# A change to a kernel

A Trainium2 kernel in raw Bass. Each change is traced through the code before it is run; then its result is given, and at the end why.

## The inputs

From the reference program:

~~~python
D_MODEL = 1024
BATCH = 1
SEQ = 512
DEPTH = 1
EPS = 1e-6
POOL_WINDOWS = (2, 4, 8, 16)
POOL_GROUPS = 4
POOL_WIDTH = D_MODEL // 2
POOL_GROUP_DIM = POOL_WIDTH // POOL_GROUPS
DN_HEADS = 8
DN_HEAD_DIM = 128
DN_WIDTH = DN_HEADS * DN_HEAD_DIM
CONV_WIDTH = 4
CHUNK = 64
PEER_HEADS = 8
N_KEYS = 128
N_EXPERTS = N_KEYS * N_KEYS
PEER_TOPK = 16
PEER_HALF = 128
PEER_QUERY_DIM = 2 * PEER_HALF
PEER_BLOCK = 64
SPLIT_POINTS = (
    POOL_WIDTH,
    POOL_WIDTH + 3 * DN_WIDTH,
    POOL_WIDTH + 4 * DN_WIDTH,
    POOL_WIDTH + 4 * DN_WIDTH + DN_HEADS,
    POOL_WIDTH + 4 * DN_WIDTH + 2 * DN_HEADS,
    POOL_WIDTH + 4 * DN_WIDTH + 2 * DN_HEADS + D_MODEL,
)
IN_COLS = POOL_WIDTH + 4 * DN_WIDTH + 2 * DN_HEADS + 2 * D_MODEL
HEAD_DIM = 64
NSA_HEADS = 8
NSA_KV_HEADS = 2
SWA_HEADS = 8
SWA_KV_HEADS = 2
CMP_BLOCK = 32
CMP_STRIDE = 16
CMP_HIDDEN = 256
SLC_BLOCK = 64
N_SELECT = 16
NSA_WINDOW = 512
SWA_WINDOW = 128
Q_BLOCK = 128
RMS_EPS = 1e-6
NEG = -1e30
def setup_inputs(seed=0):
    out = dict(first_inputs(seed))
    for name, value in second_inputs(seed + 1).items():
        if name != "x":
            out[name + "_2"] = value
    return out
def setup_inputs(seed=0):
    import zlib
    import numpy as np
    out = dict(_drawn_inputs(seed))
    spreads = {}
    factors = {'b_ada_2': 4.03, 'g_post_2': 2.67, 'pe_cmp_k_2': 64.0, 'pe_cmp_v_2': 8.0}
    for name, (base, spread) in spreads.items():
        noise = np.random.default_rng([zlib.crc32(name.encode()), seed]).standard_normal(out[name].shape)
        drawn = base * np.exp(spread * noise) if base else spread * noise
        out[name] = __import__('jax').numpy.asarray(drawn.astype(out[name].dtype))
    for name, factor in factors.items():
        out[name] = (out[name] * factor).astype(out[name].dtype)
    return out
~~~

## The kernel

This version passes the check below. Parts that the changes do not touch are left out, as marked.

~~~python
import numpy as np
import concourse.bass as bass
from concourse import mybir
from contextlib import ExitStack
D = 1024
S = 512
P = 128
KT = D // P
TT = S // P
HEADS = 8
HD = 128
TOPK = 16
# ... lines 13 to 16 left out
BLOCK_T = 64
NC_CMP = 31
NSA_SCALE = 0.125
# ... lines 20 to 46 left out
        self.sem, self.names = sem, names
    def done(self, rnd, name):
        return rnd * len(self.names) + self.names.index(name) + 1
def program(nc, x_in, stream, params_in, consts_in, keys_in, out):
# ... lines 51 to 54 left out
    with ExitStack() as ctx:
        def sb(name, cols, dt=f32):
            return ctx.enter_context(nc.sbuf_tensor(name, [P, cols], dt))
        def sem(name):
            return ctx.enter_context(nc.semaphore(name))
# ... lines 60 to 62 left out
        acts = sb("acts", 2 * KT * S)
# ... lines 64 to 68 left out
        work = sb("work", 31600)
        ps = ctx.enter_context(nc.psum_tensor("ps", [P, 8, 512], f32))
        def const(name):
            a, w = CONST[name]
            return consts[:, a:a + w]
        def param(name):
            a, w = PARAM[name]
            return params[:, a:a + w]
        ident, ones, upper, iota = (const(n) for n in ("ident", "ones", "upper", "iota"))
        def view(base, at, *dims):
            n = int(np.prod(dims))
            assert at + n <= base.shape[1], (at, dims)
            v = base[:, at:at + n]
            if len(dims) == 1:
                return v
            names = "abcd"[:len(dims)]
            return v.rearrange(f"p ({' '.join(names)}) -> p {' '.join(names)}", **dict(zip(names, dims)))
# ... lines 86 to 90 left out
        XT = view(acts, 0, KT, S)
        XN = view(acts, KT * S, KT, S)
# ... lines 93 to 107 left out
        zero_exp, zero_v, zero_w, rtok, RS16 = sm.take(8), sm.take(8), sm.take(8), sm.take(TT), sm.take(16)
# ... lines 109 to 111 left out
        XA = r1.take(4, 16 + S)
        pool_tmp = Region(work, SIDE - 2 * (16 + S)).take(2, 16 + S)
        RAW, CONV = r1.take(2, 3 + S), r1.take(2, S)
        class Slot:
            def __init__(self, region):
                t = region.take
                self.sq, self.ed, self.et, self.df = t(2, S), t(TT, HD), t(TT, HD), t(TT, HD)
# ... lines 119 to 122 left out
                self.gu = self.sq[:, 0, :].rearrange("p (c t) -> p c t", c=TT)
                self.x = self.sq[:, 1, :].rearrange("p (c t) -> p c t", c=TT)
        slots = [Slot(Region(acts)), Slot(Region(work, SIDE))]
        IN_HI = -(-r1.at // 8) * 8
        r2 = Region(work)
# ... lines 128 to 135 left out
        TR = Region(work, 31600 - 1536)
        I1T, I2T, GTT = TR.take(S), TR.take(S), TR.take(S)
        r3 = Region(work)
        ONE_A, ONE_B = r3.take(16, P), r3.take(16, P)
        GB = r3.take(2, EXPERTS_A, BLOCK_T)
        def split_at(name, base, at, *dims):
            t = nc.alloc_sbuf_tensor_at(name, [P, int(np.prod(dims))], mybir.dt.float32r, offset=base + 4 * at)
            return view(t, 0, *dims)
        UH, UL = split_at("up_hi", work_at, 0, GROUP, 1024), split_at("up_lo", work_at, 4096, GROUP, 1024)
        WH, WL = (split_at("act_hi", work_at, 8192, 2, GROUP, S), split_at("act_lo", work_at, 12288, 2, GROUP, S))
        GG = view(work, 16384, 2, 8, GROUP, BLOCK_T)
        XH, XL = split_at("x_hi", work_at, 20480, KT, S), split_at("x_lo", work_at, 24576, KT, S)
        GE = view(work, 28672, 2, S)
# ... lines 149 to 152 left out
        X_HI1, W_HI1 = split_at("xn_hi_1", acts_at, 0, KT, S), split_at("w_hi_1", work_at, IN_HI, 2, 1024)
        BA_HI, BA_LO = split_at("ba_hi", work_at, IN_HI + 2048, KT * 16), split_at("ba_lo", work_at, IN_HI + 2176, KT * 16)
# ... lines 155 to 160 stand in the diff
        M_HI2 = split_at("merged_hi_2", work_at, at2, KT, S)
        W_HI3 = split_at("w_hi_3", work_at, at2 + 3 * TT * S, 2, 1024)
        KK, XC = r5.take(5, S), r5.take(2, 2, S)
        X_HI2, W_HI2 = split_at("xn_hi_2", work_at, r5.at, KT, S), split_at("w_hi_2", work_at, r5.at + KT * S, 2, 1024)
        VT = Region(work, r5.at + KT * S).take(TT, 384)
        CB, HID = r5.take(2, 16, 62), r5.take(2, 2, 62)
        r6 = Region(work, at2)
        SS, PT = r6.take(3, TT, S), view(acts, KT * S, 2, TT, S)
        w_loaded = [sem(f"w_loaded_{s}") for s in range(RING)]
        tile_done = sem("tile_done")
        bank_free = [sem(f"bank_free_{b}") for b in range(4)]
        x_loaded, par_loaded, keys_loaded = sem("x_loaded"), sem("par_loaded"), sem("keys_loaded")
        v_chain, a_chain, g_chain = sem("v_chain"), sem("a_chain"), sem("g_chain")
# ... lines 174 to 179 stand in the diff
        T_STEPS = ["sumsq", "spread", "turn", "gram", "decay", "lt", "t1"]
        A_STEPS = ["sq", "root", "ktok", "e", "eg", "lts"]
        V_STEPS = ["rd", "norm", "vb", "gu", "diff", "l", "at", "tt", "t"]
# ... lines 183 to 204 left out
        gate_written = [sem(f"gate_written_{p}") for p in range(2)]
        gate_loaded = [sem(f"gate_loaded_{p}") for p in range(2)]
        gelu_done, w_done, y_done, acc_done = sem("gelu_done"), sem("w_done"), sem("y_done"), sem("acc_done")
        x_hi, x_lo, split_hi, split_lo, prod_done = (sem(n) for n in ("x_hi", "x_lo", "split_hi", "split_lo", "prod_done"))
# ... lines 209 to 239 left out
        def pair_side(v, level, side):
            return v.rearrange("p (a s n) -> p a s n", s=2, n=2 ** level)[:, :, side, :]
        IN_TILES, DN_TILES, IN2_TILES, OUT_TILES = 52, 16, 41, 16
        SPLIT_BEFORE = {STREAM["w_in"]: 0, STREAM["dn_up"]: IN_TILES, STREAM["w_in_2"]: IN_TILES + DN_TILES,
                        STREAM["o_nsa"]: IN_TILES + DN_TILES + IN2_TILES}
        X_IN, X_DELTA, X_MERGED, X_IN2, X_ATTN, X_MERGED2 = range(6)
# ... lines 246 to 251 stand in the diff
            with sp.Fori(0, loops) as i:
                for s in range(RING):
                    sp.wait_ge(tile_done, i * RING + (s + 1))
                    sp.dma_start(ring[:, s, :], stream[ds(i * RING + (RING + s), 1), :, :]
                                 .rearrange("o p n -> p (o n)")).then_inc(w_loaded[s], 16)
            for n in range(RING * (loops + 1), N_STREAM):
                sp.wait_ge(tile_done, n - RING + 1)
                sp.dma_start(ring[:, n % RING, :], stream[n, :, :]).then_inc(w_loaded[n % RING], 16)
        @block.gpsimd
        def _(pool):
# ... lines 262 to 269 left out
            first = const("first").rearrange("p (g n) -> p g n", g=4)
            for g in range(4):
                pool.wait_ge(bank_free[g], 1)
                src = XA[:, g, :]
                for x in range(g + 1):
                    dst = pool_tmp[:, x % 2, :]
                    link(g_.tensor_tensor(dst[:, 16:], src[:, 16:], src[:, 16 - 2 ** x:16 + S - 2 ** x], ALU.add))
                    src = dst
                link(g_.tensor_tensor(RS16, src[:, 16:32], first[:, g, :], ALU.mult))
                link(g_.tensor_tensor(RS16, RS16, XA[:, g, 16:32], ALU.subtract))
                link(g_.tensor_scalar(src[:, 16:], src[:, 16:], 1.0 / 2 ** (g + 1), None, ALU.mult))
                link(g_.tensor_tensor(XA[:, g, 16:], src[:, 16:], XA[:, g, 16:], ALU.subtract))
# ... lines 282 to 314 left out
            for d in range(KT):
                pool.wait_ge(bank_free[d % 4], (60 + d) // 4 + 1)
                g_.tensor_tensor(XN[:, d, :], GT[:, d, :], GT[:, 8 + d, :], ALU.add).then_inc(merged, 1)
# ... lines 318 to 338 left out
            def load(g, par):
                pool.dma_start(GG[:, par, :, :, :].rearrange("p c e t -> p c (e t)"),
                               gate_dram[:, :, ds(g * GROUP, GROUP), :].rearrange("c p e t -> p c (e t)"))\
                    .then_inc(gate_loaded[par], 16)
            for par in range(2):
                pool.wait_ge(gate_written[par], 16 * (S // BLOCK_T // 2) + 16)
# ... lines 345 to 351 left out
            for m in range(124, 129):
                pool.wait_ge(bank_free[m % 4], m // 4 + 1)
            for g in range(2):
                src = KK[g * 64:(g + 1) * 64, :, :]
                pool.dma_start(XC[0:64, :, g, :], src[:, 0:2, :]).then_inc(xc_ready, 16)
                pool.dma_start(XC[64:128, :, g, 0:S - 1], src[:, 0:2, 1:S]).then_inc(xc_ready, 16)
            for g in range(2):
                src = KK[g * 64:(g + 1) * 64, :, :]
                for half in range(2):
                    pool.dma_start(KD[half * 64:(half + 1) * 64, :, g, :], src[:, 2:5, :]).then_inc(dup_done, 16)
# ... lines 362 to 368 left out
            for d in range(KT):
                pool.wait_ge(bank_free[(137 + d) % 4], (137 + d) // 4 + 1)
                g_.tensor_tensor(XN[:, d, :], GT2[:, d, :], GT2[:, 8 + d, :], ALU.add).then_inc(merged, 1)
            pool.wait_ge(dup_done, 64)
        @block.scalar
        def _(act):
# ... lines 375 to 379 left out
            def take(m, dst, func, i=None, per=8):
                return nc.scalar.activation(dst, ps[:, m % 4, :], func)
            def tile_high(n0, t, dst, i=None):
                n, later = n0 + t, 0 if i is None else i
                act.wait_ge(w_loaded[n % RING], later * 16 + 16 * (n // RING + 1))
                if t >= 2:
                    act.wait_ge(tile_done, later * 8 + (n - 1))
# ... lines 387 to 402 stand in the diff
            nc.scalar.activation(BA_HI, param("w_ba"), ACT.Copy).then_inc(ba_hi, 1)
            for t in range(2):
                tile_high(0, t, W_HI1)
            for k in range(KT):
                act.wait_ge(norm_part, k + 1)
                x_high(k, XN, X_HI1)
            for m in range(4):
                act.wait_ge(tile_done, m + 1)
                tile_high(0, m + 2, W_HI1)
                take(m, XA[:, m, 16:], ACT.Copy).then_inc(bank_free[m % 4], 1)
            def raw_of(y, i=None):
# ... lines 414 to 417 left out
                take(4 + y, RAW[:, y % 2, 3:], ACT.Copy).then_inc(bank_free[y % 4], 1)
# ... lines 419 to 432 left out
            for u in range(8):
                act.wait_ge(tile_done, 29 + u)
                tile_high(0, 30 + u, W_HI1)
                take(28 + u, Z[:, u, :], ACT.Silu).then_inc(bank_free[u % 4], 1)
            act.wait_ge(pool_ready, 1)
            for u in range(16):
# ... lines 439 to 441 left out
                take(36 + u, GT[:, u, :], ACT.Sigmoid).then_inc(bank_free[u % 4], 1)
            for g in range(4):
                act.wait_ge(pooly_done, g + 1)
                nc.scalar.activation(XA[:, g, 16:], ps[:, 4 + g, :], ACT.Copy,
                                     scale=param("pool_scale")[:, g:g + 1]).then_inc(yt_ready, 1)
# ... lines 447 to 451 left out
            nc.scalar.activation(sp_b, sp_a, ACT.Ln, bias=1.0).then_inc(ba_a, 1)
# ... lines 453 to 461 left out
            for r in range(HEADS // 2):
# ... lines 463 to 470 left out
                def sq(p, h, s, b):
                    nc.scalar.activation(s.sq[:, 0, :], QKV[:, h, :], ACT.Square)
                    nc.scalar.activation(s.sq[:, 1, :], QKV[:, 8 + h, :], ACT.Square).then_inc(dA[p].sem, 1)
# ... lines 474 to 490 left out
                for fn in (sq, root_qk, ktok):
# ... lines 492 to 506 left out
                def osq(p, h, s, b):
                    act.wait_ge(dV[p].sem, dV[p].done(r, f"o{TT - 1}"))
                    for c in range(TT):
                        last = nc.scalar.activation(s.x[:, c, :], s.t[:, c, :], ACT.Square,
                                                    accum_out=s.oss[:, c:c + 1])
                    link(last)
                    nc.scalar.activation(s.ors, s.oss, ACT.Sqrt, scale=1.0 / HD, bias=const("eps")[:, 0:1])\
# ... lines 514 to 517 left out
            act.dma_start(view(acts, 0, KT * S), x_in).then_inc(x_loaded, 16)
# ... lines 519 to 522 left out
            for t in range(DN_TILES):
                act.wait_ge(tile_done, nd + t + 1)
                if t + 2 < DN_TILES:
                    tile_high(nd, t + 2, W_HID)
# ... lines 527 to 536 stand in the diff
                    act.wait_ge(tile_done, STREAM["query"] + hz + 1)
                    take(76 + hz, QP[:, hz, :], ACT.Copy).then_inc(bank_free[hz % 4], 1)
# ... lines 539 to 546 left out
            nc.scalar.activation(TOP.rearrange("p c h k -> p (c h k)"), view(CAND_FLAT, 0, 512), ACT.Exp)\
                .then_inc(ge_ready, 1)
            nc.scalar.activation(zero_exp[:, 0:1], ea[:, 0:1], ACT.Copy).then_inc(gate_out, 4)
            nc.scalar.activation(zero_exp[:, 1:2], ea[:, 0:1], ACT.Copy).then_inc(gate_written[0], 16)
            nc.scalar.activation(zero_exp[:, 2:3], ea[:, 0:1], ACT.Copy).then_inc(gate_written[1], 16)
            for n, dst in enumerate((I1T, I2T, GTT)):
                act.wait_ge(turned, n + 1)
                nc.scalar.activation(dst, ps[:, 4 + n, :], ACT.Copy).then_inc(turned_read, 1)
            nc.scalar.activation(XH.rearrange("p k t -> p (k t)"), view(acts, KT * S, KT * S), ACT.Copy)\
                .then_inc(x_hi, 1)
            with act.Fori(0, S // BLOCK_T // 2) as cc:
                for par in range(2):
                    act.wait_ge(gate_written[par], cc * 16 + 16)
                    with act.Fori(0, BLOCK_T // 16) as j:
                        for q in range(4):
                            act.wait_ge(token_mm, cc * (32 * 4) + j * 16 + (par * 64 + 4 * (q + 1) + 16))
                            nc.scalar.activation(
                                GB[:, par, :, ds(j * 16 + 4 * q, 4)],
                                ps[:, 4 + q, :].rearrange("p (t i) -> p i t", t=4), ACT.Copy)\
                                .then_inc(gate_out, 1)
# ... lines 567 to 574 stand in the diff
                if freed is not None:
                    act.wait_ge(tile_done, nth((freed + 1, 16), i))
                nc.scalar.activation(dst, ring[:, n % RING, :], ACT.Copy).then_inc(split_hi, 1)
# ... lines 578 to 586 left out
            def acts_of(g, e, i=None):
                act.wait_ge(tile_done, nth((down_tile(g, e) + 1, 16), i))
# ... lines 589 to 594 stand in the diff
                for e in range(GROUP):
                    high_up(g, e, i)
# ... lines 597 to 613 left out
                for g in range(2, 4):
                    step(g, i - 1)
# ... lines 616 to 626 stand in the diff
                tile_high(n0, t, W_HI2)
            for k in range(KT):
                act.wait_ge(norm_part, KT + k + 1)
                x_high(k, XN, X_HI2)
            for u in range(16):
                act.wait_ge(tile_done, n0 + u + 1)
                tile_high(n0, u + 2, W_HI2)
                take(92 + u, QA[:, u, :] if u < 8 else ZZ[:, u - 8, :], ACT.Copy if u < 8 else ACT.Silu)\
                    .then_inc(bank_free[u % 4], 1)
            with act.Fori(0, 2) as i:
                for u in range(8):
                    act.wait_ge(tile_done, i * 8 + (n0 + 17 + u))
                    tile_high(n0, 18 + u, W_HI2, i)
                    take(108 + u, GT2[:, ds(i * 8 + u, 1), :].rearrange("p o t -> p (o t)"), ACT.Sigmoid)\
                        .then_inc(bank_free[u % 4], 1)
            for u in range(5):
                act.wait_ge(tile_done, n0 + 33 + u)
                tile_high(n0, 34 + u, W_HI2)
                take(124 + u, KK[:, u, :], ACT.Copy).then_inc(bank_free[u % 4], 1)
# ... lines 646 to 660 left out
            def exps(u):
                kind, h = UNITS[u]
                par = u % 3
# ... lines 664 to 666 left out
                for i in range(TT):
                    w, _ = key_cols(kind, i)
                    last = nc.scalar.activation(SS[:, par, i, 0:w], SS[:, par, i, 0:w], ACT.Exp,
                                                bias=nm[:, par, i:i + 1], scale=NSA_SCALE,
                                                accum_out=den[:, par, i:i + 1])
                last.then_inc(at_exp, 1)
            def copies(u):
                kind, h = UNITS[u]
                par = u % 2
                if u >= 2:
                    act.wait_ge(at_out, u - 1)
                for x, (kt, tiles) in enumerate(turns(kind)):
# ... lines 679 to 682 left out
                    nc.scalar.activation(PT[0:m, par, kt, a:b], ps[0:m, 4 + chunk % 2, a:b], ACT.Copy)\
# ... lines 684 to 700 left out
            for t in range(OUT_TILES):
# ... lines 702 to 704 left out
                if 4 <= t < 8:
                    for d in range(2 * (t - 4), 2 * (t - 3)):
                        act.wait_ge(merged, KT + d + 1)
# ... lines 708 to 716 stand in the diff
            act.wait_ge(out_written, 16)
        @block.vector
        def _(dve):
# ... lines 720 to 725 left out
            def norm(j, src, dst, weight, part=None):
                link(v.tensor_scalar(w32, weight, float(np.sqrt(D)), None, ALU.mult))
                dve.wait_ge(rs_out, j + 1)
                link(v.reciprocal(rtok, rtok))
                v.tensor_tensor(RS[:, :].rearrange("p (c t) -> p c t", c=TT), over(ident, 1, TT), over(rtok, 2, P),
                                ALU.mult).then_inc(norm_diag, 1)
                dve.wait_ge(norm_bc, j + 1)
                for k in range(KT):
                    last = v.scalar_tensor_tensor(dst[:, k, :], src[:, k, :], w32[:, k:k + 1], ps[:, 7, :],
                                                  ALU.mult, ALU.mult)
                    if part:
                        last.then_inc(part, 1)
                return last
            def tile_low(n0, t, hi, i=None):
                n = n0 + t
                dve.wait_ge(tile_hi, nth((SPLIT_BEFORE[n0] + t + 1, 8), i))
                v.tensor_tensor(RING_LO[:, n % RING, :], ring[:, n % RING, :], hi[:, t % 2, :].bitcast(f32),
                                ALU.subtract).then_inc(tile_lo, 1)
            def x_low(j, k, src, hi, lo):
                dve.wait_ge(xn_hi, 8 * j + k + 1)
                v.tensor_tensor(lo[:, k, :], src[:, k, :], hi[:, k, :].bitcast(f32), ALU.subtract).then_inc(xn_lo, 1)
            v.memset(XA[:, :, 0:16], 0.0)
            v.memset(pool_tmp[:, :, 0:16], 0.0).then_inc(pads, 1)
            v.memset(RAW[:, :, 0:3], 0.0).then_inc(conv_done, 2)
# ... lines 750 to 756 stand in the diff
                tile_low(0, t, W_HI1)
            for k in range(KT):
                x_low(X_IN, k, XN, X_HI1, X_LO)
            dve.wait_ge(ba_hi, 1)
            v.tensor_tensor(BA_LO, param("w_ba"), BA_HI.bitcast(f32), ALU.subtract).then_inc(ba_lo, 1)
            for m in range(4):
                tile_low(0, m + 2, W_HI1)
            with dve.Fori(0, 3) as i:
                for u in range(8):
                    tile_low(0, 6 + u, W_HI1, i)
                    raw, y = RAW[:, u % 2, :], CONV[:, u % 2, :]
                    dve.wait_ge(bank_free[u % 4], i * 2 + (u // 4 + 2))
                    dve.wait_ge(silu_done, i * 8 + (u + 1))
                    dve.wait_ge(conv_done, i * 8 + (u + 2))
                    def w(tap):
                        return param("conv_w")[:, ds(i * 32 + (u * 4 + tap), 1)]
# ... lines 773 to 779 left out
            for d in range(KT):
                dve.wait_ge(tile_done, 53 + d // 2)
                v.tensor_tensor(GT[:, d, :], GT[:, d, :], ps[:, d % 4, :], ALU.mult).then_inc(bank_free[d % 4], 1)
            dve.wait_ge(ba_done, 1)
            logits = ps[:, 4, 0:64].rearrange("p (c n) -> p c n", c=TT)
            link(v.tensor_tensor(a_in, logits[:, :, 8:16], over(param("dt_bias"), 1, TT), ALU.add))
# ... lines 786 to 798 left out
            for r in range(HEADS // 2):
# ... lines 800 to 833 left out
                def level0(p, h, s, b):
                    dve.wait_ge(dG[p].sem, dG[p].done(r, "lk0"))
                    v.tensor_tensor(s.tt, over(ident, 1, TT), s.lk, ALU.subtract).then_inc(dV[p].sem, 1)
# ... lines 837 to 880 left out
                def fin(p, h, s, b):
                    dve.wait_ge(dT[p].sem, dT[p].done(r, "turn_o"))
                    v.scalar_tensor_tensor(Z[:, h, :], ps[:, b + 2, :], param("dn_norm_w"), Z[:, h, :],
# ... lines 884 to 890 left out
            for d in range(KT):
                dve.wait_ge(tile_done, nd + d + 1)
                v.tensor_tensor(GT[:, 8 + d, :], GT[:, 8 + d, :], ps[:, d % 4, :], ALU.mult)\
# ... lines 894 to 900 stand in the diff
                dve.wait_ge(tile_done, STREAM["mix_out"] + d + 1)
                v.tensor_tensor(XT[:, d, :], XT[:, d, :], ps[:, d % 4, :], ALU.add).then_inc(bank_free[d % 4], 1)
            for b in range(4):
                dve.wait_ge(bank_free[b], 19)
            norm(1, XT, XN, param("ffn_norm_w")).then_inc(norm_done, 1)
# ... lines 906 to 940 left out
            gtmp = view(CAND_FLAT, 0, TT, 8, TOPK)
            v.tensor_tensor(gtmp, TOP, TOP[:, :, :, 0:1].broadcast_to([P, TT, 8, TOPK]), ALU.subtract)\
# ... lines 943 to 959 left out
            link(v.tensor_tensor(mod, ps[:, 3, 0:24], param("b_ada"), ALU.add))
            link(v.scalar_tensor_tensor(g_eff, mod[:, 8:16], 1.0, param("g_pre"), ALU.add, ALU.mult))
            dve.wait_ge(ge_ready, 1)
# ... lines 963 to 970 stand in the diff
                    dve.wait_ge(token_mm, j * 16 + (u + 4))
                    for one, key, ready in ((ONE_A, I1T, onehot_a), (ONE_B, I2T, onehot_b)):
# ... lines 973 to 975 left out
            def low(index, n, hi, lo, i):
                dve.wait_ge(split_hi, nth((index + 1, 16), i))
                v.tensor_tensor(lo, ring[:, n % RING, :], hi.bitcast(f32), ALU.subtract).then_inc(split_lo, 1)
# ... lines 979 to 984 left out
            def weigh(g, e, i=None):
# ... lines 986 to 989 left out
                v.tensor_tensor(ge.rearrange("p (c t) -> p c t", t=BLOCK_T), ge.rearrange("p (c t) -> p c t", t=BLOCK_T),
                                GG[:, g % 2, :, e, :], ALU.mult).then_inc(prod_done, 1)
                dve.wait_ge(w_hi, nth((4 * g + e + 1, 8), i))
                v.tensor_tensor(WL[:, g % 2, e, :], ge, WH[:, g % 2, e, :].bitcast(f32), ALU.subtract)\
                    .then_inc(w_done, 1)
            def accumulate(g, i=None):
                n = e0 + 8 * g + 8 if g < 31 else e0 + 252
                for d in range(KT):
# ... lines 998 to 1001 left out
                    dve.wait_ge(acc_done, nth((8 * g + d + 1, 16), i))
                    v.tensor_tensor(XT[:, d, :], XT[:, d, :], ps[:, 2 + d % 4, :], ALU.add).then_inc(acc_done, 1)
            def step(g, i=None):
# ... lines 1005 to 1008 left out
                    weigh(g + 1, e, i)
                if g < 30:
# ... lines 1011 to 1018 stand in the diff
                if e < 2:
                    low_down(0, e + 2)
# ... lines 1021 to 1025 left out
                    step(g, i)
            step(30)
            for e in range(GROUP):
# ... lines 1029 to 1036 stand in the diff
            n0 = STREAM["w_in_2"]
            for t in range(2):
                tile_low(n0, t, W_HI2)
            for k in range(KT):
                x_low(X_IN2, k, XN, X_HI2, X_LO)
# ... lines 1042 to 1048 left out
            for kv in range(2):
                for m in range(16):
                    last = v.tensor_scalar(CB[:, kv, m, :].rearrange("p (g n) -> p g n", g=2),
                                           XC[:, kv, :, 2 * m:2 * m + 16 * (NC_CMP - 1) + 1:16],
                                           param("pe_k" if kv == 0 else "pe_v")[:, m:m + 1], None, ALU.add)
                last.then_inc(cb_ready, 1)
            def scale(u):
                kind, h = UNITS[u]
                par = u % 3
# ... lines 1058 to 1061 left out
                for i in range(TT):
                    w, k0 = key_cols(kind, i)
                    if kind == "cmp":
                        bias = const("cmp")[:, i * NC_CMP:(i + 1) * NC_CMP]
                    elif kind == "swa":
                        bias = const("window")[:, 2 * P - w:2 * P]
                    else:
                        bias = const("alibi")[:, S - w:S]
                    last = v.scalar_tensor_tensor(SS[:, par, i, 0:w], bias, slope, ps[:, i, 0:w], ALU.mult, ALU.add)
# ... lines 1071 to 1076 left out
                if kind == "swa":
                    link(v.tensor_scalar(mx[:, par, :], mx[:, par, :], NSA_SCALE, param("sinks")[:, h:h + 1],
                                         ALU.mult, ALU.max))
                    v.tensor_scalar(nm[:, par, :], mx[:, par, :], -1.0, None, ALU.mult).then_inc(at_scaled, 1)
                else:
                    v.tensor_scalar(nm[:, par, :], mx[:, par, :], -NSA_SCALE, None, ALU.mult).then_inc(at_scaled, 1)
            def factors(u):
                kind, h = UNITS[u]
                par = u % 3
                dve.wait_ge(at_exp, u + 1)
                if kind == "swa":
                    link(v.tensor_tensor(den[:, par, :], den[:, par, :], esink[:, par, :], ALU.add))
                    v.reciprocal(fac[:, par, :], den[:, par, :]).then_inc(at_fac, 1)
# ... lines 1090 to 1094 left out
                v.tensor_tensor(fac[:, par, :], fac[:, par, :], gn[:, :, b], ALU.mult).then_inc(at_fac, 1)
            def gate_out_tile(u):
                kind, h = UNITS[u]
                if h % 2 == 1 and kind in ("win", "swa"):
                    t = h // 2 + (4 if kind == "swa" else 0)
                    dve.wait_ge(at_out, u + 1)
                    v.tensor_tensor(QA[:, t, :], ps[:, 6 + t % 2, :], ZZ[:, t, :], ALU.mult).then_inc(o_ready, 1)
# ... lines 1102 to 1121 left out
            for t in range(8):
                dve.wait_ge(tile_done, no + t + 1)
                for d in (2 * t, 2 * t + 1):
                    v.tensor_tensor(GT2[:, d, :], GT2[:, d, :], ps[:, (129 + d) % 4, :], ALU.mult)\
                        .then_inc(bank_free[(129 + d) % 4], 1)
                tile_low(no, t + 2, W_HI3)
                if t >= 4:
                    for d in range(2 * (t - 4), 2 * (t - 3)):
                        x_low(X_MERGED2, d, XN, M_HI2, X_LO)
# ... lines 1131 to 1137 stand in the diff
            last.then_inc(out_ready, 1)
        @block.tensor
        def _(pe):
            def mm(o, lhsT, rhs, start=True, stop=True):
                return nc.tensor.matmul(o, lhsT, rhs, start=start, stop=stop, skip_group_check=True)
# ... lines 1143 to 1145 left out
            def project(n, m, x, i=None):
                w = weights(n, 0 if i is None else i)
                if m >= 4:
                    pe.wait_ge(bank_free[m % 4], m // 4 if i is None else i * 2 + m // 4)
                for k in range(KT):
                    last = mm(ps[:, m % 4, :], w[:, k * P:(k + 1) * P], x[:, k, :], k == 0, k == KT - 1)
                last.then_inc(tile_done, 1)
            def three(o, wh, wl, xh, xl, first, last):
                mm(o, wh, xh, first, False)
                mm(o, wh, xl, False, False)
                return mm(o, wl, xh, False, last)
            def project_split(n0, t, m, j, wh, x, i=None):
                s = (n0 + t) % RING
                pe.wait_ge(tile_lo, nth((SPLIT_BEFORE[n0] + t + 1, 8), i))
                if m >= 4:
                    pe.wait_ge(bank_free[m % 4], m // 4 if i is None else i * 2 + m // 4)
# ... lines 1162 to 1168 left out
            def project_half(n, m, x):
                w = weights(n)
                for o in range(2):
                    pe.wait_ge(bank_free[(m + o) % 4], (m + o) // 4)
                    for k in range(4):
                        last = mm(ps[:, (m + o) % 4, :], w[:, o * 512 + k * P:o * 512 + (k + 1) * P],
                                  x[:, k, :], k == 0, k == 3)
                last.then_inc(tile_done, 1)
            def project_half_split(n0, t, m, k0):
                s = (n0 + t) % RING
                pe.wait_ge(tile_lo, SPLIT_BEFORE[n0] + t + 1)
                for o in range(2):
                    pe.wait_ge(bank_free[(m + o) % 4], (m + o) // 4)
                    for k in range(4):
                        pe.wait_ge(xn_lo, 8 * X_ATTN + k0 + k + 1)
                        ks = slice(o * 512 + k * P, o * 512 + (k + 1) * P)
                        last = three(ps[:, (m + o) % 4, :], W_HI3[:, t % 2, ks], RING_LO[:, s, ks],
# ... lines 1186 to 1194 stand in the diff
                mm(ps[:, 7, :], ones, RS[:, :]).then_inc(norm_bc, 1)
            pe.wait_ge(par_loaded, 32)
            sum_squares(0, XN)
# ... lines 1198 to 1204 left out
            for g in range(4):
                mm(ps[:, 4 + g, :], param("pool_w")[:, g * P:(g + 1) * P], XA[:, g, 16:]).then_inc(pooly_done, 1)
# ... lines 1207 to 1218 left out
            mm(ps[:, 5, 0:TT * 8], upper, g_log.rearrange("p c h -> p (c h)")).then_inc(gc_done, 1)
            pe.wait_ge(gc_ready, 1)
            for r in range(HEADS // 2):
# ... lines 1222 to 1224 left out
                def sumsq(p, h, s, b):
                    pe.wait_ge(dA[p].sem, dA[p].done(r, "sq"))
                    for x in range(8):
                        last = mm(ps[:, b, x:x + 1], s.sq[:, x // 4, (x % 4) * P:(x % 4 + 1) * P], ones[:, 0:1])
                    last.then_inc(dT[p].sem, 1)
                def spread(p, h, s, b):
                    pe.wait_ge(dV[p].sem, dV[p].done(r, "rd"))
                    mm(ps[:, b, :], ones, s.sq[:, 0, :])
                    mm(ps[:, b + 1, :], ones, s.sq[:, 1, :]).then_inc(dT[p].sem, 1)
# ... lines 1234 to 1238 left out
                def turn(p, h, s, b):
                    pe.wait_ge(dV[p].sem, dV[p].done(r, "norm"))
# ... lines 1241 to 1246 left out
                def decay(p, h, s, b):
                    pe.wait_ge(dV[p].sem, dV[p].done(r, "gu"))
                    pe.wait_ge(dA[p].sem, dA[p].done(r, "ktok"))
                    mm(ps[:, b, :], ones, s.gu.rearrange("p c t -> p (c t)")).then_inc(dT[p].sem, 1)
# ... lines 1251 to 1259 left out
                for l in range(1, LEVELS):
# ... lines 1261 to 1264 left out
                    def tx(p, h, s, b):
                        pe.wait_ge(dA[p].sem, dA[p].done(r, f"x{l}"))
                        for c in range(TT):
                            if l < LEVELS - 1:
                                mm(ps[:, b + 2, c * 64:(c + 1) * 64], s.tt[:, c, :], pair_side(s.x[:, c, :], l, 0))
                        for c in range(TT):
                            last = mm(ps[:, b + 3, c * 64:(c + 1) * 64], s.x[:, c, :], pair_side(s.tt[:, c, :], l, 1))
# ... lines 1272 to 1274 left out
                for c in range(TT):
                    def pq(p, h, s, b):
                        pe.wait_ge(dV[p].sem, dV[p].done(r, f"o{c - 1}"))
                        mm(ps[:, b, 0:P], QKV[:, 8 + h, c * P:(c + 1) * P], s.state)
                        mm(ps[:, b, P:2 * P], QKV[:, h, c * P:(c + 1) * P], s.state).then_inc(dT[p].sem, 1)
                    def vnew(p, h, s, b):
                        pe.wait_ge(dV[p].sem, dV[p].done(r, f"r{c}" if c else f"u{LEVELS - 1}"))
                        mm(ps[:, b + 1, 0:P], s.tt[:, c, :], s.r if c else s.vb[:, 0, :]).then_inc(dT[p].sem, 1)
                    def outs(p, h, s, b):
                        pe.wait_ge(dA[p].sem, dA[p].done(r, f"vn{c}"))
                        pe.wait_ge(dG[p].sem, dG[p].done(r, "kdec"))
                        last = mm(ps[:, b + 1, P:2 * P], s.et[:, c, :], s.vn)
                        if c < TT - 1:
                            last = mm(ps[:, b + 1, 2 * P:3 * P], s.kt[:, c, :], s.vn)
# ... lines 1289 to 1296 left out
                pe.wait_ge(dV[p].sem, dV[p].done(3, "fin"))
            for u in range(8):
# ... lines 1299 to 1305 stand in the diff
                if hz < 16:
                    project(STREAM["query"] + hz, 76 + hz, XN)
                if hz:
                    q = hz - 1
                    pe.wait_ge(bank_free[(76 + q) % 4], (76 + q) // 4 + 1)
                    if q >= 4:
                        pe.wait_ge(sc_ready, q - 3)
                    for c in range(TT):
                        last = mm(ps[:, 4 + q % 4, c * P:(c + 1) * P], QP[:, q, c * P:(c + 1) * P], keys[:, q, :])
                    last.then_inc(sc_done, 1)
            pe.wait_ge(bank_free[3], 23)
            for u in range(24):
                w = weights(STREAM["ada"] + u)
                for k in range(KT):
                    last = mm(ps[:, 3, u:u + 1], w[:, k * P:(k + 1) * P], param("c")[:, k:k + 1], k == 0, k == KT - 1)
# ... lines 1321 to 1331 left out
            with pe.Fori(0, S // 16) as j:
                for u in range(16):
# ... lines 1334 to 1337 left out
                    mm(ps[:, 4 + u // 4, (u % 4) * P:(u % 4 + 1) * P], ONE_B[:, u, :], ONE_A[:, u, :])\
                        .then_inc(token_mm, 1)
            pe.wait_ge(x_lo, 1)
# ... lines 1341 to 1350 left out
            def expert_out(g, i=None):
                pe.wait_ge(split_lo, nth((8 * g + SPLIT_U[3] + 1 if g < 31 else 256, 16), i))
                pe.wait_ge(w_done, nth((4 * g + 4, 8), i))
                for d in range(KT):
                    pe.wait_ge(acc_done, nth((8 * g + d + 5, 16), i))
# ... lines 1356 to 1401 left out
            for b in range(4):
                pe.wait_ge(bank_free[b], (129 - b + 3) // 4)
# ... lines 1404 to 1442 left out
            def values(u):
                kind, h = UNITS[u]
                par, p0, t = u % 2, 64 * (h % 2), h // 2 + (4 if kind == "swa" else 0)
# ... lines 1446 to 1449 left out
                if kind == "cmp":
                    last = mm(o, VC[0:NC_CMP, h // 4, :], PT[0:NC_CMP, par, 0, :], True, False)
                elif kind == "swa":
                    for i in range(TT):
                        for kt in range(max(0, i - 1), i + 1):
                            v = VT[:, kt, 256 + (h // 4) * 64:256 + (h // 4 + 1) * 64]
                            last = mm(o[:, i * P:(i + 1) * P], v, PT[:, par, kt, i * P:(i + 1) * P],
                                      kt == max(0, i - 1), kt == i)
                else:
                    b = 0 if kind == "slc" else 128
                    for kt in range(TT):
                        v = VT[:, kt, b + (h // 4) * 64:b + (h // 4 + 1) * 64]
                        last = mm(o[:, kt * P:], v, PT[:, par, kt, kt * P:], False, kind == "win" and kt == TT - 1)
# ... lines 1463 to 1473 left out
            no = STREAM["o_nsa"]
            for u in range(8):
# ... lines 1476 to 1482 stand in the diff
        "ident": p == j,
        "ones": np.ones((P, P)),
# ... lines 1485 to 1501 left out
    parts["eps"] = np.broadcast_to([[EPS, D * EPS]], (P, 2))
# ... lines 1503 to 1549 left out
    both = np.stack([one["peer_keys_1"], one["peer_keys_2"]], axis=1)
# ... lines 1551 to 1567 left out
~~~

## The check

Each version is built for the chip and then run in the instruction-level simulator with its race detector on. The run must end, and the outputs must be finite and agree with the reference within bounds. A version can fail by a data race, a semaphore race, a deadlock, NaN or inf, wrong values, a read of memory that it has not written, or a refusal by the build. The simulator fills memory that was never written with NaN and refuses most reads of bytes that still belong to an earlier tile.

## Change 1, to the kernel above

~~~diff
--- before.py
+++ after.py
@@ -155,6 +155,7 @@
         r5 = Region(work)
         QA, ZZ, GT2, KD = r5.take(8, S), r5.take(8, S), r5.take(16, S), r5.take(3, 2, S)
         at2 = r5.at
+        SQ1 = view(work, 0, KT, S)
         Z_HI, Z_LO = split_at("delta_hi", work_at, 0, KT, S), split_at("delta_lo", work_at, 24 * S, KT, S)
         M_HI1, W_HID = split_at("merged_hi_1", work_at, 8 * S, KT, S), split_at("w_hi_d", work_at, 16 * S, 2, 1024)
         O_HI, O_LO = split_at("attn_hi", work_at, 8 * S, 8, S), split_at("attn_lo", work_at, 0, 8, S)
@@ -174,6 +175,7 @@
         rs_out = sem("rs_out")
         norm_diag, norm_bc = sem("norm_diag"), sem("norm_bc")
         norm_sq, norm_ss, norm_done = sem("norm_sq"), sem("norm_ss"), sem("norm_done")
+        x_part, final_part = [sem(f"x_part_{q}") for q in range(4)], sem("final_part")
         pads, conv_part, conv_done, silu_done = sem("pads"), sem("conv_part"), sem("conv_done"), sem("silu_done")
         pool_ready, pooly_done, yt_ready = sem("pool_ready"), sem("pooly_done"), sem("yt_ready")
         ba_done, ba_v, ba_a, gc_done, gc_ready = sem("ba_done"), sem("ba_v"), sem("ba_a"), sem("gc_done"), sem("gc_ready")
@@ -246,6 +248,7 @@
         block = ctx.enter_context(nc.Block())
         @block.sync
         def _(sp):
+            sp.wait_ge(x_part[3], 16)
             for s in range(RING):
                 sp.dma_start(ring[:, s, :], stream[s, :, :]).then_inc(w_loaded[s], 16)
             loops = (N_STREAM - RING) // RING
@@ -387,16 +390,18 @@
                 nc.scalar.activation(dst[:, t % 2, :], ring[:, n % RING, :], ACT.Copy).then_inc(tile_hi, 1)
             def x_high(k, src, dst):
                 nc.scalar.activation(dst[:, k, :], src[:, k, :], ACT.Copy).then_inc(xn_hi, 1)
-            def square(j, src):
-                nc.scalar.activation(view(acts, KT * S, KT * S), src, ACT.Square).then_inc(norm_sq, 1)
+            def square(k, src, dst):
+                nc.scalar.activation(dst[:, k, :], src[:, k, :], ACT.Square).then_inc(norm_sq, 1)
             def root(j):
                 act.wait_ge(norm_ss, j + 1)
                 nc.scalar.activation(rtok, ps[:, 7, 0:TT], ACT.Sqrt, bias=const("eps")[:, 1:2]).then_inc(rs_out, 1)
-            act.dma_start(view(acts, 0, KT * S), x_in).then_inc(x_loaded, 16)
+            for q in range(4):
+                act.dma_start(view(acts, q * 2 * S, 2 * S), x_in[:, q * 2 * S:(q + 1) * 2 * S]).then_inc(x_part[q], 16)
             act.dma_start(params[:, :], params_in).then_inc(par_loaded, 16)
             act.dma_start(consts[:, :], consts_in).then_inc(par_loaded, 16)
-            act.wait_ge(x_loaded, 16)
-            square(0, view(acts, 0, KT * S))
+            for k in range(KT):
+                act.wait_ge(x_part[k // 2], 16)
+                square(k, XT, XN)
             act.wait_ge(par_loaded, 32)
             root(0)
             nc.scalar.activation(ea, param("a_log"), ACT.Exp).then_inc(silu_done, 2)
@@ -527,10 +532,11 @@
                 if t < KT:
                     act.wait_ge(merged, t + 1)
                     x_high(t, XN, M_HI1)
+                else:
+                    d = t - KT
+                    act.wait_ge(bank_free[d % 4], (68 + d) // 4 + 1)
+                    square(d, XT, SQ1)
             act.dma_start(keys.rearrange("p a b -> p (a b)"), keys_in).then_inc(keys_loaded, 16)
-            for b in range(4):
-                act.wait_ge(bank_free[b], 19)
-            square(1, view(acts, 0, KT * S))
             root(1)
             for hz in range(17):
                 if hz < 16:
@@ -567,8 +573,7 @@
                     act.wait_ge(gate_out, cc * 32 + (16 * (par + 1) + 4))
                     act.dma_start(gate_dram[ds(cc * 2 + par, 1), :, :, :].rearrange("o p i t -> p (o i t)"),
                                   GB[:, par, :, :].rearrange("p i t -> p (i t)")).then_inc(gate_written[par], 16)
-            for par in range(2):
-                act.wait_ge(gate_written[par], 16 * (S // BLOCK_T // 2) + 16)
+            act.wait_ge(x_lo, 1)
             e0 = STREAM["experts"]
             def high(n, dst, freed, i):
                 act.wait_ge(w_loaded[n % RING], nth((16 * (n // RING + 1), 32), i))
@@ -589,6 +594,9 @@
                 if g or e >= 2:
                     act.wait_ge(w_done, nth((4 * g + e - 1, 8), i))
                 nc.scalar.activation(GE[:, e % 2, :], ps[:, e % 2, :], ACT.Gelu).then_inc(gelu_done, 1)
+                if g == 0 and e == 0:
+                    for par in range(2):
+                        act.wait_ge(gate_written[par], 16 * (S // BLOCK_T // 2) + 16)
                 act.wait_ge(prod_done, nth((4 * g + e + 1, 8), i))
                 nc.scalar.activation(WH[:, g % 2, e, :], GE[:, e % 2, :], ACT.Copy).then_inc(w_hi, 1)
             def step(g, i=None):
@@ -616,11 +624,13 @@
             step(30)
             for e in range(GROUP):
                 high_up(31, e)
-            act.wait_ge(acc_done, 8 * 32 + 8)
-            square(2, view(acts, 0, KT * S))
+            for d in range(KT):
+                act.wait_ge(acc_done, 8 * 32 + d + 1)
+                square(d, XT, XN)
             root(2)
-            act.wait_ge(norm_done, 2)
-            square(3, view(acts, 0, KT * S))
+            for k in range(KT):
+                act.wait_ge(final_part, k + 1)
+                square(k, XT, XN)
             root(3)
             n0 = STREAM["w_in_2"]
             for t in range(2):
@@ -708,9 +718,8 @@
                         x_high(d, XN, M_HI2)
                 if t >= 8:
                     take(145 + t - 8, ZZ[:, t - 8, :], ACT.Copy).then_inc(bank_free[(145 + t - 8) % 4], 1)
-            for u in range(4, 8):
-                act.wait_ge(bank_free[(145 + u) % 4], (145 + u) // 4 + 1)
-            square(4, ZZ.rearrange("p k t -> p (k t)"))
+                    act.wait_ge(bank_free[(145 + t - 8) % 4], (145 + t - 8) // 4 + 1)
+                    square(t - 8, ZZ, SQ1)
             root(4)
             act.wait_ge(out_ready, 1)
             act.dma_start(out, view(acts, 0, KT * S)).then_inc(out_written, 16)
@@ -750,7 +759,6 @@
             v.memset(zero_v, 0.0).then_inc(token_mm, 16)
             v.memset(zero_w, 0.0).then_inc(acc_done, 8)
             dve.wait_ge(par_loaded, 32)
-            dve.wait_ge(x_loaded, 16)
             dve.wait_ge(acc_done, 8)
             norm(0, XT, XN, param("mix_norm_w"), norm_part)
             for t in range(2):
@@ -894,7 +902,7 @@
                     .then_inc(bank_free[d % 4], 1)
                 tile_low(nd, d + 2, W_HID)
                 x_low(X_MERGED, d, XN, M_HI1, X_LO)
-            dve.wait_ge(x_loaded, 32)
+            dve.wait_ge(x_loaded, 16)
             for d in range(KT):
                 if d + 10 < DN_TILES:
                     tile_low(nd, d + 10, W_HID)
@@ -963,8 +971,6 @@
             link(v.tensor_reduce(GSUM, TOP, AX.X, ALU.add))
             link(v.reciprocal(GSUM, GSUM))
             v.tensor_tensor(TOP, TOP, over(GSUM, 3, TOPK), ALU.mult).then_inc(gate_ready, 1)
-            dve.wait_ge(x_hi, 1)
-            v.tensor_tensor(XL, XN, XH.bitcast(f32), ALU.subtract).then_inc(x_lo, 1)
             dve.wait_ge(turned_read, 3)
             with dve.Fori(0, S // 16) as j:
                 for u in range(0, 16, 4):
@@ -1011,8 +1017,8 @@
                     for e in range(2):
                         low_down(g + 2, e, i)
                 accumulate(g, i)
-            for par in range(2):
-                dve.wait_ge(gate_written[par], 16 * (S // BLOCK_T // 2) + 16)
+            dve.wait_ge(x_hi, 1)
+            v.tensor_tensor(XL, XN, XH.bitcast(f32), ALU.subtract).then_inc(x_lo, 1)
             for e in range(2):
                 low_down(0, e)
             for e in range(GROUP):
@@ -1029,8 +1035,8 @@
                 low_up(31, e)
             accumulate(31)
             dve.wait_ge(acc_done, 8 * 32 + 8)
-            norm(2, XT, XT, param("final_norm_w")).then_inc(norm_done, 1)
-            dve.wait_ge(norm_done, 2)
+            norm(2, XT, XT, param("final_norm_w"), final_part)
+            dve.wait_ge(final_part, KT)
             link(norm(3, XT, XN, g_eff))
             for k in range(KT):
                 v.tensor_scalar(XN[:, k, :], XN[:, k, :], mod[:, k:k + 1], None, ALU.add).then_inc(norm_part, 1)
@@ -1131,7 +1137,7 @@
             for t in range(10, OUT_TILES):
                 tile_low(no, t, W_HI3)
             norm(4, ZZ, ZZ, param("g_post")).then_inc(norm_done, 1)
-            dve.wait_ge(norm_done, 3)
+            dve.wait_ge(norm_done, 2)
             for k in range(KT):
                 last = v.scalar_tensor_tensor(XT[:, k, :], ZZ[:, k, :], mod[:, 16 + k:17 + k], XT[:, k, :],
                                               ALU.mult, ALU.add)
@@ -1186,9 +1192,9 @@
                                      O_HI[:, k0 + k, :], O_LO[:, k0 + k, :], k == 0, k == 3)
                 last.then_inc(tile_done, 1)
             def sum_squares(j, sq):
-                pe.wait_ge(norm_sq, j + 1)
-                for c in range(TT):
-                    for k in range(KT):
+                for k in range(KT):
+                    pe.wait_ge(norm_sq, 8 * j + k + 1)
+                    for c in range(TT):
                         last = mm(ps[:, 7, c:c + 1], sq[:, k, c * P:(c + 1) * P], ones[:, 0:1], k == 0, k == KT - 1)
                 last.then_inc(norm_ss, 1)
                 pe.wait_ge(norm_diag, j + 1)
@@ -1299,7 +1305,7 @@
                 project_split(STREAM["dn_up"], u, 60 + u, X_DELTA, W_HID, (Z_HI, Z_LO))
             for u in range(8, 16):
                 project_split(STREAM["dn_up"], u, 60 + u, X_MERGED, W_HID, (M_HI1, X_LO))
-            sum_squares(1, XN)
+            sum_squares(1, SQ1)
             pe.wait_ge(norm_done, 1)
             pe.wait_ge(keys_loaded, 16)
             for hz in range(17):
@@ -1476,7 +1482,7 @@
                 project_half_split(no, u, 129 + 2 * u, 0 if u < 4 else 4)
             for u in range(8):
                 project_split(no, 8 + u, 145 + u, X_MERGED2, W_HI3, (M_HI2, X_LO))
-            sum_squares(4, XN)
+            sum_squares(4, SQ1)
 def shape_constants():
     p, j = np.arange(P)[:, None], np.arange(P)[None, :]
     parts = {
~~~

### Trace

1. The hunks, in order.
- `SQ1 = view(work, 0, KT, S)`: columns 0..4095 of `work`.
- New semaphores `x_part[0..3]` and `final_part`.
- SP waits for `x_part[3]` at 16 before the ring loads.
- `square` works on one k slice. The load of x becomes four DMAs. Norm 0 squares XT into XN per k.
- Norm 1 squares move into the `DN_TILES` loop, into SQ1. The `bank_free[b], 19` waits on ACT go.
- ACT: the `gate_written` waits are replaced by `x_lo` at 1 and reappear in `acts_of` after the first Gelu.
- Norms 2 and 3 square per slice, on `acc_done` and `final_part`.
- Norm 4 squares ZZ into SQ1 inside the `OUT_TILES` loop.
- DVE: the first `x_loaded` wait goes, and 32 becomes 16.
- DVE: the XL subtraction moves after the token loop and replaces the `gate_written` waits.
- DVE: norm 2 signals `final_part`, and `norm_done` 3 becomes 2.
- PE `sum_squares`: k becomes the outer loop and c the inner one, on bank 7.
- PE: `sum_squares(1)` and `sum_squares(4)` read SQ1.

2. The load of x. Part q covers columns q·1024..(q+1)·1024, which are XT slices 2q and 2q+1. `act.wait_ge(x_part[k // 2], 16)` gives k=0→0, k=3→1, k=7→3. Each DMA has its own semaphore at the full 16. Does DVE read XT early without its `x_loaded` wait? `norm` reads `src` after `dve.wait_ge(rs_out, j + 1)`. `root(0)` raises `rs_out`, and ACT issues it after all four `x_part` waits. That closes it. SP's wait on `x_part[3]` depends only on ACT's opening DMAs, so no cycle forms.

3. Semaphore counts.
- `x_loaded`: only the reload at line 518 still increments it, so 16 is right.
- `norm_done`: norm 1 gives 1, norm 2 no longer increments it, norm 4 gives 2. PE waits for 1 and DVE for 2.
- `norm_sq`: five norms of 8 squares each. The waits `8 * j + k + 1` run 1..8 for j=0, 17..24 for j=2 and 33..40 for j=4.
- `final_part`: `last.then_inc(part, 1)` per k gives 1..8. ACT waits for k+1 and DVE for 8.

All four agree.

4. `sum_squares` accumulation flags. `mm` passes `start=k == 0` and `stop=k == KT - 1`, with `skip_group_check=True`. The output `ps[:, 7, c:c + 1]` is 128 partitions by one column. All four c lie in bank 7 and cover all four quadrants. The Trainium skill, page "PSUM — Partial Sum Buffer", says a matmul with `first_mm` clears the written-bits of the whole 2 KiB bank on the quadrants it writes and leaves the data. A later matmul without the flag adds where the bit is set and overwrites where it is clear. The question: do four groups open at once in one bank keep their first term?

5. The new loop by hand, with s(k,c) the partial sum of slice k for token tile c.
- k=0, c=0, start: bits cleared, column 0 = s(0,0), bit 0 set.
- k=0, c=1, start: bits cleared again, so bit 0 is lost. Column 1 = s(0,1).
- k=0, c=2 and c=3: the same. After c=3 only bit 3 is set.
- k=1, no start: columns 0, 1 and 2 have clear bits and are overwritten with s(1,c). Column 3 adds.
- k=2..7: all four bits are set and all columns add.

Final values: columns 0..2 hold the sum over k=1..7, and column 3 holds the sum over k=0..7. In the old order each c ran its eight matmuls before the next start, so a clear touched only finished columns, whose data stays.

6. The effect on the output. `root` computes `Sqrt` of `ps[:, 7, 0:TT]` plus D·EPS. For tokens 0..383 the sum lacks 128 of 1024 features, about 7/8 of the true value. The reciprocal is then too large by sqrt(8/7) ≈ 1.069. `norm` multiplies every feature by it, in all five norms, including norm 2 on the residual XT, which goes to the output. The sums stay positive, so no NaN arises, and every column read has been written. The same page says this mistake gives wrong numbers and no error, and the simulator follows the written-bits. The error is about 7 % on three quarters of the tokens, from norm 0 on, on every schedule.

7. SQ1 in norm 1. SQ1 shares bytes with `Z_HI` (offset 0, 4096 columns). Tiles u=0..7 of `dn_up` read `Z_HI`. The first square is at t=8, after `act.wait_ge(tile_done, nd + t + 1)`, so nine tiles are complete and those reads are over. Tiles 8..15 use `M_HI1` at 4096.., `W_HID` at 8192.. and `X_LO`. The definition of `X_LO` is left out. Is XT slice d final? Tile u=8+d has m=68+d. DVE's add increments `bank_free[d % 4]`. For d=0, (68)//4+1 = 18, the release of m=68. For d=7, 75//4+1 = 19 on bank 3, which equals the old constant 19. PE reads SQ1 under `norm_sq` 9..16. The next writers of those bytes, such as QP, follow `root(1)`. That suspicion closes on the `tile_done` wait.

8. SQ1 in norm 4. It overlaps QA and `O_LO` (offset 0). `project_half_split` reads `O_LO` in tiles 0..7. The first square is at t=8, where `take` must already follow the completion of tile 8; that wait is in lines 702 to 704, which are left out. The new wait for t=8 is bank 145%4 = 1 at 145//4+1 = 37. For t=15 it is bank 0 at 39. Each is the count reached by ACT's own `take`, which orders the ZZ write before the square. With u=7 the formula matches the removed wait, 152//4+1 = 39.

9. Norms 2 and 3. `acc_done` starts at 8, so the add for g=31, slice d, waits for 248+d+1 and raises the count to 257+d. ACT waits for 256+d+1, which matches. The square writes XN. The norm 3 squares overwrite XN slice k after `final_part`, which follows `rs_out` 3 and so PE's reads in `sum_squares(2)`. XT slice k is written by DVE before `final_part` k+1.

10. The expert start. XL spans columns 24576..28671 and XH 20480..24575; TR starts at 30064. ACT now waits only for `x_lo`, which DVE raises after its token loop. `ONE_A` and `ONE_B` take columns 0..4095, under UH. GB starts at 4096, and its extent depends on `EXPERTS_A`, which is left out. With 128 it ends at 20479, under UL, WH, WL and GG. ACT issues the GB stores and no longer waits for them before the split. WH is written after the moved waits, and WL after `w_hi`. UL (4096..8191) lies under GB parity 0 and is written by DVE's `low_up`, whose `gate_written` waits are gone. Its waits in lines 979 to 984 and `high_up` in lines 578 to 586 are left out, so the order against the last parity-0 store cannot be shown either way.

11. Weighing. The lost first term in bank 7 follows from printed lines, holds on every schedule and starts in norm 0. It raises no error during the run and shows at the comparison. A race of the UL write against the last GB store, from step 10, would be reported earlier, but it rests on lines that are left out and is only possible. The forecast is finite outputs outside the bounds.

Verdict before the run: it gives wrong values (chance of passing: 4 in 100).

### Result

The version failed with a data race.

~~~text
PsumBankConflict: PSUM bank conflict (core 0): PE WRITE(ps) and the earlier DVE READ(ps) both use PSUM bank 7, partitions 0-31, and nothing orders them: the earlier instruction is DVE instruction #2109 and engine PE is only synchronized with DVE instructions through #2102.
Prior Instruction I-5737 : DVE TensorScalarPtr out=[dt.float32@acts_set+3584:[[8192, 128], [1, 512]]] in=[dt.float32@acts_set+3584:[[8192, 128], [1, 512]], dt.float32@small_set+7:[[1024, 128], [1, 1]], dt.float32@ps_set+3584:[[4096, 128], [1, 512]]] op0=AluOpType.mult reverse0=False op1=AluOpType.mult reverse1=False apply_transpose=False is_tensor_scalar_addr=False is_scalar_tensor_tensor=True is_tensor_tensor_scan=False negate_second_output=False  update:S[final_part]++1
Current Instruction I-10535 :  PE Matmult wait:S[norm_sq]>=25 out=[dt.float32@ps_set+3584:[[4096, 128], [1, 1]]] in=[dt.float32@consts_set+128:[[2498, 128], [1, 1]], dt.float32@acts_set+4096:[[8192, 128], [1, 128]]] start_tensor_calc=True stop_tensor_calc=False tile_size=(128, 128) tile_position=(0, 0) 
~~~

## Trying a fix

The PE matmul waits for `norm_sq` at 25, that is 8·3+0+1: the first write of `sum_squares(3)`. The earlier DVE read of bank 7 is `norm(2, XT, XT, ...)` at k=7, since 3584 = 7·512. ACT squares slice 0 after `act.wait_ge(final_part, k + 1)` with k=0, so PE learns only of the first of the eight `final_part` increments (#2102, against #2109). The per-slice squares that replaced the whole-norm `norm_done` wait set this off. PE has to wait for `final_part` at 8; placing that in `sum_squares` keeps the squares sliced. Likewise `k == 0` clears the bank's written-bits for each c, as step 5 found, which loses the k=0 terms of columns 0..2. Only the first matmul may clear them.

~~~diff
--- before.py
+++ after.py
@@ -1193,8 +1193,11 @@
                 last.then_inc(tile_done, 1)
             def sum_squares(j, sq):
+                if j == 3:
+                    pe.wait_ge(final_part, KT)
                 for k in range(KT):
                     pe.wait_ge(norm_sq, 8 * j + k + 1)
                     for c in range(TT):
-                        last = mm(ps[:, 7, c:c + 1], sq[:, k, c * P:(c + 1) * P], ones[:, 0:1], k == 0, k == KT - 1)
+                        last = mm(ps[:, 7, c:c + 1], sq[:, k, c * P:(c + 1) * P], ones[:, 0:1],
+                                  k == 0 and c == 0, k == KT - 1)
                 last.then_inc(norm_ss, 1)
                 pe.wait_ge(norm_diag, j + 1)
~~~

The eighth `final_part` increment follows every bank 7 read of norm 2. DVE reaches it after `norm_bc`, which PE has already given, so the wait cannot deadlock. With one clear, columns 1..3 overwrite at k=0 and all four add afterwards. The run got past the expert start before it stopped, which lessens the doubt of step 10. What remains is norm 4 with SQ1 over `O_LO`, whose order likely rests on the left-out `tile_done` wait. Chance of passing: 86 in 100.

The patched version passed the check.

The patched version passed, so the bank 7 order and the single clearing matmul hold together in the simulator; neither part of the patch was run alone, and the patched version was not run on a chip. The patch is a cure. It gives up the overlap of PE's norm 3 sums with DVE's norm 2 multiplies, while ACT's squares stay sliced. The forecast's "likely rests on the left-out `tile_done` wait" was a guess at lines 702 to 704. The order that step 10 left open also rests on left-out lines; the passing run reported no race there.

## Why change 1 failed

The deciding rule is in the message and in the Trainium skill, page "PSUM — Partial Sum Buffer": two engines in one bank and quadrant at once raise `PSUM_COLLISION`, and colliding reads mostly return wrong data. Before the change, `act.wait_ge(norm_done, 2)` ahead of `square(3, ...)` covered all eight reads. A chip is exposed too whenever the two overlap (not run).

The trace in hindsight. Step 9 went wrong: "The norm 3 squares overwrite XN slice k after `final_part`, which follows `rs_out` 3 and so PE's reads in `sum_squares(2)`." That sentence is true of XN, but the step checked the SBUF operands XN and XT only, and did not ask what else `act.wait_ge(norm_done, 2)` had guarded. The printed `norm` loop reads `ps[:, 7, :]` for every k, and step 3 had already listed `final_part` as 1..8 with ACT waiting for k+1.

Steps 4 to 6 recount correctly by the skill's written-bit rule, but no run reached the comparison with that fault in place, so its wrong values were not shown. The forecast in step 11 of finite outputs outside the bounds, and the verdict drawn from it, were false: the conflict, which no step had found, is reported during the run, before any comparison.

To carry over. When a wait for a whole phase becomes a per-slice wait, follow the first slice's semaphore chain to the next matmul and check whether the producer's remaining slices still read or write a PSUM bank and quadrant that the matmul writes.
